# Hybrid state-space and attention block with adaptive modulation, prefill and decode

A Trainium2 kernel in Tile, and a series of changes to it. Each change is traced through the code, then its result is given.

Phases are written as Python generators that yield a cost estimate, and `run` interleaves a main stream with a side stream by a credit computed from those costs. `Weights` brings weight tiles into three `wr` slots with DMAs on the Sync queue, in the order in which `get` hands them out. TensorE accumulates in PSUM tiles of tags `d` and `s`, and VectorE, ScalarE and GpSimd do the elementwise work and the copies in SBUF. Tile derives the semaphores from tile accesses and gives each tag its slots in the order of first writes. `build` calls `_program` three times: once for the cost ratios, once for the weight order, and once for the kernel itself.

## The inputs

The reference program's inputs, by name, type and shape:

~~~text
x_prompt: float32 [1, 512, 1024]
x_sample: float32 [8, 1, 1024]
c_prompt: float32 [1, 1024]
c_sample: float32 [8, 1024]
cache_nsa_kv: float32 [20, 128, 4, 4, 64]
page_table: int32 [8, 2]
cache_win_kv: float32 [8, 256, 2, 4, 64]
state_ssm: float32 [8, 32, 64, 128]
state_ssm_conv: float32 [8, 3, 3072]
state_ffn_conv: float32 [8, 2, 5632]
ada_w: float32 [1024, 6144]
ada_b: float32 [6144]
norm1_w: float32 [1024]
norm2_w: float32 [1024]
final_norm_w: float32 [1024]
w_in: float32 [1024, 9808]
ssm_conv_w: float32 [4, 3072]
ssm_conv_b: float32 [3072]
ssm_dt_bias: float32 [32]
ssm_A_log: float32 [32]
ssm_D: float32 [32]
ssm_norm_w: float32 [2048]
cmp_pe_k: float32 [32, 64]
cmp_w1_k: float32 [32, 64, 128]
cmp_w2_k: float32 [128, 64]
cmp_pe_v: float32 [32, 64]
cmp_w1_v: float32 [32, 64, 128]
cmp_w2_v: float32 [128, 64]
w_ssm_out: float32 [2048, 1024]
w_att_out: float32 [1024, 1024]
w_out: float32 [1024, 1024]
ffn_w_up: float32 [1024, 5632]
ffn_conv_w: float32 [3, 5632]
ffn_conv_b: float32 [5632]
ffn_w_down: float32 [2816, 1024]
~~~

## The kernel

This version passes the check below. Parts that the changes do not touch are left out, as marked.

~~~python
import numpy as np
import concourse.bacc as bacc
import concourse.bass as bass
import concourse.tile as tile
from concourse import mybir
from concourse.bass_utils import run_bass_kernel_spmd
F32 = mybir.dt.float32
F32R = mybir.dt.float32r
BF16 = mybir.dt.bfloat16
I32 = mybir.dt.int32
AF = mybir.ActivationFunctionType
ALU = mybir.AluOpType
AX = mybir.AxisListType
PSUM = bass.MemoryType.PSUM
DRAM = bass.MemoryType.DRAM
P = 128
DM = 1024
SEQ = 512
NB = 8
T = SEQ + NB
KD = DM // P
NF = 22
NPAGE = 20
PAST = 256
EPS = 1e-6
NEG = -1e30
TINY = 1e-30
OFF = 252
N_KV = 4
Z0, XBC0, DT0, Q0, KV0, AG0, MG0 = 0, 2048, 5120, 5152, 6176, 7712, 7760
def _in_proj_tiles():
# ... lines 32 to 35 left out
    names = [("misc", 0)]
    tiles.append(misc)
    def add(name, cols):
        names.append(name)
        tiles.append(list(cols))
    for g in range(4):
        for t in range(4 * g, 4 * g + 4):
# ... lines 43 to 60 left out
TILE_NAMES, TILE_COLS = _in_proj_tiles()
TILE_INDEX = {n: i for i, n in enumerate(TILE_NAMES)}
CONST_SPEC = [
    ("ada_b", 48), ("n1w", 8), ("n2w", 8), ("fnw", 8), ("cw", 24 * 4), ("cb", 24), ("fw", 44 * 3), ("fb", 44),
    ("D", 16), ("snw", 16), ("dtb", 1), ("alog", 1), ("eps", 1), ("ident", P), ("sel9", 16), ("tri", P),
    ("negtri", P), ("mc_add", 4 * 32), ("mc_mul", 4 * 32), ("ms_blk", P), ("ms_new", 8), ("kvsel", 4), ("zero", 1),
    ("ones", P),
]
CONST_OFF = {}
_o = 0
for _n, _w in CONST_SPEC:
    CONST_OFF[_n] = (_o, _w)
    _o += _w
CONST_W = _o
PUSH = 1.3
F_CHUNKS = [(0, 8), (8, 8), (16, 6)]
def _feat(v):
    return np.ascontiguousarray(v.reshape(-1, P).T)
def _tiled(w):
    k, n = w.shape
    return np.ascontiguousarray(w.reshape(k // P, P, n // P, P).transpose(2, 1, 0, 3))
def _rope_tables():
    half = 8
    inv = (np.float32(500000.0) ** (-np.arange(half, dtype=np.float32) / np.float32(half))).astype(np.float32)
    pos = np.concatenate([np.arange(SEQ), np.full(NB, PAST)]).astype(np.float32)
    ang = (pos[None, :] * inv[:, None]).astype(np.float32)
    c, s = np.cos(ang).astype(np.float32), np.sin(ang).astype(np.float32)
# ... lines 88 to 116 left out
    def w1(w):
        return np.ascontiguousarray(w.reshape(2, 8, P, P).transpose(0, 2, 1, 3))
# ... lines 119 to 178 left out
OUT_SPEC = {
# ... lines 180 to 203 left out
class Weights:
    def __init__(self, nc, pool, jobs, order, raws=3, parts=2):
        self.nc, self.pool, self.jobs, self.raws, self.parts = nc, pool, jobs, raws, parts
        self.dry = order is None
# ... lines 208 to 211 left out
    def load(self):
        while self.loaded < len(self.order) and len(self.raw) < self.raws:
            i = self.loaded
            src, nk, _ = self.jobs[self.order[i]]
            t = self.pool.tile([P, 1024], F32, name=f"wr{i}", tag="wr", bufs=self.raws)
            self.nc.sync.dma_start(t[:, :nk * P], src)
            self.raw[i] = t
            self.loaded += 1
    def prepare(self):
# ... lines 221 to 228 left out
        if split:
            n = nk * P
            hi = self.pool.tile([P, 1024], F32R, name=f"wh{i}", tag="wh", bufs=self.parts)
            lo = self.pool.tile([P, 1024], F32R, name=f"wl{i}", tag="wl", bufs=self.parts)
# ... lines 233 to 242 left out
    def get(self, key):
        i = self.taken
        if self.dry:
            self.order.append(key)
        assert self.order[i] == key, (self.order[i], key)
        if self.ready <= i:
            self.prepare()
        assert self.ready > i
        self.taken += 1
        return self.out.pop(i)
    def drop(self, key):
        self.live.discard(key)
        for i in [i for i in self.raw if i < self.taken and self.order[i] == key]:
            del self.raw[i]
        self.prepare()
class Emit:
    def __init__(self, nc, tc, A, dump=None, order=None, plan=None):
        self.nc, self.tc, self.A = nc, tc, A
        self.order, self.plan, self.windows = order, plan, []
        self.dump = dump or (lambda name, ap: None)
        self.done = set()
        self.n = 0
    def t(self, pool, tag, shape, bufs=1, dt=F32):
        self.n += 1
        return pool.tile(list(shape), dt, name=f"{tag}_{self.n}", tag=tag, bufs=bufs)
    def ps_d(self):
        return self.t(self.ps, "d", [P, 1024], 2)
    def ps_s(self, tag="s"):
        return self.t(self.ps, tag, [P, 512], 4)
    def mm(self, out, l, r, start=True, stop=True):
        return self.nc.tensor.matmul(out, lhsT=l, rhs=r, start=start, stop=stop)
    def tt(self, out, a, b, op, eng=None):
        return (eng or self.nc.vector).tensor_tensor(out=out, in0=a, in1=b, op=op)
    def stt(self, out, a, s, b, op0, op1):
        return self.nc.vector.scalar_tensor_tensor(out=out, in0=a, scalar=s, in1=b, op0=op0, op1=op1)
    def ts(self, out, a, s1, s2=None, op0=ALU.mult, op1=None, eng=None):
        if s2 is None:
            return (eng or self.nc.vector).tensor_scalar(out=out, in0=a, scalar1=s1, scalar2=None, op0=op0)
        return (eng or self.nc.vector).tensor_scalar(out=out, in0=a, scalar1=s1, scalar2=s2, op0=op0, op1=op1)
    def act(self, out, a, func=AF.Copy, bias=None, scale=1.0, accum=None):
        kw = {}
        if bias is not None:
            kw["bias"] = bias
        if accum is not None:
            kw["accum_out"] = accum
        return self.nc.scalar.activation(out, a, func, scale=scale, **kw)
    def c(self, name, i=None, n=1):
        o, w = CONST_OFF[name]
        if i is None:
            return self.cst[:, o:o + w]
        return self.cst[:, o + i:o + i + n]
    @staticmethod
    def bc(ap, axis, n):
        u = ap.unsqueeze(axis)
        s = list(u.shape)
        s[axis] = n
        return u.to_broadcast(s)
    def need(self, flag):
        while flag not in self.done:
            yield None
    def run(self, main, side=None):
        w = len(self.windows)
        ratio = self.plan[w] * PUSH if self.plan else 1.0
        total = [0.0, 0.0]
        credit = 0.0
        alive = [main is not None, side is not None]
        def step(i):
            try:
                c = next((main, side)[i])
            except StopIteration:
                alive[i] = False
                return 0.0
            total[i] += c or 0.0
            return c
        while any(alive):
            c = step(0) if alive[0] else 0.0
            blocked = c is None
            assert not blocked or alive[1], "the main stream waits for nothing"
            credit += (c or 0.0) * ratio
            while alive[1] and (credit > 0 or blocked or not alive[0]):
                d = step(1)
                if d is None:
                    assert alive[0] and not blocked, "both streams wait"
                    break
                credit -= d
                if blocked:
                    break
            credit = max(credit, -20000.0)
        self.windows.append(total[1] / total[0] if total[0] else 1.0)
    def dense(self, key, w, nk, hi, lo, m=P):
        wh, wl = w
        d = self.ps_d()
        for k in range(nk):
            l = wh[:, k * P:k * P + m], wl[:, k * P:k * P + m]
            r = hi(k), lo(k)
            for j, (a, b) in enumerate(((0, 0), (0, 1), (1, 0))):
                for c0, t0, n in ((OFF, 0, 512 - OFF), (512, 512 - OFF, T - 512 + OFF)):
                    self.mm(d[:m, c0:c0 + n], l[a], r[b][:, t0:t0 + n], start=(k == 0 and j == 0),
                            stop=(k == nk - 1 and j == 2))
            if k == nk - 1 and key is not None:
                self.W.drop(key)
            yield 665.0
# ... lines 345 to 360 left out
    def ada(self, nb):
        d = self.ps_s()
        for kh in range(2):
            w = self.W.get(("ada", nb, kh))
            for k in range(4):
                q = k
                self.mm(d[32 * q:32 * q + 32, 0:256], self.sc[:, 4 * kh + k, :], w[:, k * 256:(k + 1) * 256],
                        start=(kh == 0), stop=(kh == 1))
            self.W.drop(("ada", nb, kh))
            yield 520.0
        s = self.t(self.cp, "adas", [P, 256], 1)
        self.act(s, d[:, 0:256])
        yield 0.0
        d2 = self.ps_s()
        for i in range(2):
            self.mm(d2[:, i * 16:(i + 1) * 16], s[:, i * P:(i + 1) * P], self.c("sel9"))
        self.tt(self.mod[:, 2 * nb:2 * nb + 2, :], d2[:, 0:32].rearrange("p (a b) -> p a b", a=2),
                self.bc(self.c("ada_b", 2 * nb, 2), 2, 16), ALU.add)
        yield 400.0
# ... lines 380 to 387 left out
    def phase_a(self):
        nc, A, cp = self.nc, self.A, self.cp
        with self.tc.tile_pool(name="pa", bufs=1) as pa:
# ... lines 391 to 456 left out
    def misc(self):
        nc, pb, cp = self.nc, self.pb, self.cp
        d = yield from self.in_tile(("misc", 0))
        S = lambda tag: self.t(pb, "S2", [P, T], 6)
# ... lines 461 to 535 left out
        for b in range(NB):
            nc.sync.dma_start(self.gates_s[16 * b:16 * b + 16, :], gs[b:b + 1, :].rearrange("o (j s) -> o j s", s=3))
        self.dump("dt", dt)
        self.dump("cs", cs)
        self.done.add("dt")
        yield 500.0
# ... lines 542 to 563 left out
    def group_in(self, g):
        pb = self.pb
        X = self.t(pb, "X", [P, 4, T], 2)
        BC = self.t(pb, "BC", [P, 2, T], 2)
# ... lines 568 to 573 left out
    def group_z(self, g):
        Z = self.t(self.pb, "Z", [P, 4, T], 1)
        self.Z[g] = Z
        for t in range(4):
            yield from self.z_tile(4 * g + t, Z[:, t, :])
        self.done.add(("z", g))
    def ssd(self, g):
        nc, pb = self.nc, self.pb
        yield from self.need("dt")
        hs = slice(8 * g, 8 * g + 8)
        cs, ex, prep = {}, {}, {}
        def load(c):
            cs[c] = self.t(pb, "csb", [P, 8, P], 1)
            nc.sync.dma_start(cs[c].rearrange("p r l -> p (r l)"),
                              self.dr_cs[g, c].rearrange("r l -> (r l)").partition_broadcast(P))
        def ahead(c):
            sl = slice(c * P, (c + 1) * P)
            csb = cs.pop(c)
            if c:
                ex[c] = self.t(pb, "csx", [P, 4, P], 2)
                for q in range(2):
                    nc.sync.dma_start(ex[c][64 * q:64 * q + 64],
                                      self.dr_cs[g, c].rearrange("(t q) l -> q t l", q=2)[q].partition_broadcast(64))
            px = self.ps_s()
            for t in range(4):
                nc.tensor.transpose(px[:, t * P:(t + 1) * P], X[:, t, sl], self.ident)
            pq = self.ps_s()
            nc.tensor.transpose(pq[:, 0:P], B[:, sl], self.ident)
            self.mm(pq[:, P:2 * P], B[:, sl], C[:, sl])
            dd = self.t(pb, "dd", [P, 2, 8], 2)
            self.tt(dd[:, 0, :], csb[:, :, P - 1], self.ncs[:, c, hs], ALU.add, nc.gpsimd)
            self.act(dd[:, 0, :], dd[:, 0, :], AF.Exp)
            self.act(dd[:, 1, :], csb[:, :, P - 1], AF.Exp)
            E = [self.t(pb, "E", [P, 4, P], 4) for _ in range(2)]
            for i in range(2):
                for r in range(4 * i, 4 * i + 4):
                    self.ts(E[i][:, r % 4, :], csb[:, r, :], self.ncs[:, c, 8 * g + r:8 * g + r + 1], 0.0, ALU.add, ALU.min)
                self.act(E[i], E[i], AF.Exp)
            if c < 3:
                load(c + 1)
            xdt = self.t(pb, "xdt", [P, 8, 64], 2)
            self.tt(xdt, px.rearrange("p (r d) -> p r d", r=8), self.bc(self.dtT[:, c, hs], 2, 64), ALU.mult)
            bt = self.t(pb, "bt", [P, P], 2)
            self.act(bt, pq[:, 0:P])
            cbm = self.t(pb, "cbm", [P, P], 1)
            self.tt(cbm, pq[:, P:2 * P], self.c("tri"), ALU.mult)
            xdd = self.t(pb, "xdd", [P, 8, 64], 2)
            self.tt(xdd, xdt, self.bc(dd[:, 0, :], 2, 64), ALU.mult, nc.gpsimd)
            for i in range(2):
                self.tt(E[i], E[i], self.bc(cbm, 1, 4), ALU.mult)
            prep[c] = E, dd, xdt, xdd, bt
        load(0)
        yield from self.need(("in", g))
        X, B, C = self.X[g], self.BC[g][:, 0, :], self.BC[g][:, 1, :]
        ahead(0)
        yield 4000.0
        H = None
        for c in range(4):
            sl = slice(c * P, (c + 1) * P)
            if c < 3:
                ahead(c + 1)
                yield 4000.0
            E, dd, xdt, xdd, bt = prep.pop(c)
            pst = self.ps_s()
            self.mm(pst, bt, xdd.rearrange("p r d -> p (r d)"))
            Hn = self.t(pb, "H", [P, 8, 64], 2)
            pst3 = pst.rearrange("p (r d) -> p r d", r=8)
            if c == 0:
                nc.vector.tensor_copy(Hn, pst3)
            else:
                self.tt(Hn, H, self.bc(dd[:, 1, :], 2, 64), ALU.mult, nc.gpsimd)
                self.tt(Hn, Hn, pst3, ALU.add)
            yield 1000.0
            py = self.ps_s()
            py = py.rearrange("p (t l) -> p t l", t=4)
            if c:
                self.act(ex[c], ex[c], AF.Exp)
                po = self.ps_s()
                po = po.rearrange("p (t l) -> p t l", t=4)
            for t in range(4):
                for q in range(2):
                    r = 2 * t + q
                    self.mm(py[64 * q:64 * q + 64, t, :], xdt[:, r, :], E[r // 4][:, r % 4, :])
                if c:
                    self.mm(po[:, t, :], H[:, 2 * t:2 * t + 2, :].rearrange("p r d -> p (r d)"), C[:, sl])
                yield 500.0
            H = Hn
# ... lines 661 to 664 left out
            yd = self.t(pb, "yd", [P, 4, P], 2)
            self.tt(yd, X[:, :, sl], self.bc(self.c("D", 4 * g, 4), 2, P), ALU.mult, nc.gpsimd)
            if c:
                e = ex.pop(c)
# ... lines 669 to 675 left out
    def gate(self, g, yd, sl):
        nc, pb = self.nc, self.pb
        n = sl.stop - sl.start
        Z, Y = self.Z[g], self.Y[g]
# ... lines 680 to 688 left out
    def ssm_step(self, g):
# ... lines 690 to 692 left out
        X, BC = self.X[g], self.BC[g]
# ... lines 694 to 710 left out
        st = {}
        def load(b):
            st[b] = self.t(pb, "st", [P, 4, P], 2)
            nc.sync.dma_start(st[b], self.A["sst"][g, b])
# ... lines 715 to 739 left out
    def y1(self, g):
        yield from self.need(("ssm", g))
        Y = self.Y[g]
        for j in range(4):
            w = self.W.get(("so", g, j))
            for i in range(2):
                n = 2 * j + i
                ww = tuple(v[:, i * 512:(i + 1) * 512] for v in w)
                d = yield from self.dense(("so", g, j) if i else None, ww, 4, lambda k: Y[:, 0, k, :], lambda k: Y[:, 1, k, :])
                if g == 0:
                    self.act(self.Y1[:, n, :], d[:, OFF:OFF + T])
                else:
                    self.tt(self.Y1[:, n, :], self.Y1[:, n, :], d[:, OFF:OFF + T], ALU.add)
        self.Y[g] = None
        self.done.add(("yfree", g + 1))
# ... lines 755 to 762 left out
    def cmp_tile(self, h):
        nc, pc = self.nc, self.pc
        d = yield from self.in_tile(("cmp", h))
        R = self.t(pc, "R", [P, T], 2)
# ... lines 767 to 769 left out
        for j in range(2):
            src = R[64 * j:64 * j + 64, 0:SEQ].rearrange("p (n s) -> p n s", s=2)
            for s in range(2):
                dst = self.KP[64 * s:64 * s + 64, j, h, 0:256]
                if s == j:
                    self.act(dst, src[:, :, s])
                else:
                    nc.gpsimd.tensor_copy(dst, src[:, :, s])
        self.done.add(("cmp", h))
    def setup_c(self):
        nc, A, pc = self.nc, self.A, self.pc
        self.ropet = self.t(self.mid, "rope", [P, 2, T])
        nc.sync.dma_start(self.ropet, A["rope"])
        pg = self.t(self.mid, "page", [P, 16], dt=I32)
        nc.sync.dma_start(pg, A["page"][0].partition_broadcast(P))
        io = self.t(self.mid, "iota", [P, 16], dt=I32)
        nc.gpsimd.iota(io, [[0, 16]], base=0, channel_multiplier=1)
        self.idx = self.t(self.mid, "idx", [P, 16], dt=I32)
        self.stt(self.idx, pg, P, io, ALU.mult, ALU.add)
        mid = self.mid
        self.kc_hi = self.t(mid, "kc_hi", [P, 4, 32], dt=F32R)
        self.kc_lo = self.t(mid, "kc_lo", [P, 4, 32], dt=F32R)
        self.kc_s = self.t(mid, "kc_s", [P, 2, P])
        self.vc = self.t(mid, "vc", [P, 4, 2, P])
        nc.gpsimd.memset(self.vc, 0.0)
        self.vc_s = self.t(mid, "vc_s", [P, 4, 64])
        self.qs = self.t(mid, "qs", [P, 2, 2, P])
        nc.gpsimd.memset(self.qs, 0.0)
        self.kn = self.t(mid, "kn", [P, 2, 2, NB])
        self.vn = self.t(mid, "vn", [NB, 2, 4, 64])
    def gather(self, out, src, i):
        self.nc.gpsimd.indirect_dma_start(out=out, out_offset=None, in_=src,
# ... lines 802 to 808 left out
        self.KS = self.t(pc, "KS", [P, 16, 2, 4, 64])
        for i in range(16):
            self.gather(self.KS[:, i].rearrange("p k h n -> p (k h n)"), A["pool_cmp"], i)
        self.w2k = self.t(pc, "w2k", [P, P])
        nc.sync.dma_start(self.w2k, A["w2k"])
        self.w2v = self.t(pc, "w2v", [P, 64])
        nc.sync.dma_start(self.w2v, A["w2v"])
    def compress_s(self, j):
        nc, pc = self.nc, self.pc
        if j == 0:
            yield 25000.0
        pb = self.ps_s(), self.ps_s()
        for half in range(2):
            w = self.W.get(("w1", j, half))
            o = pb[half].rearrange("p (h i n) -> p i h n", h=4, i=16)
            for i in range(8):
                self.mm(o, w[:, i * P:(i + 1) * P], self.KS[:, :, j, :, i:64:8], start=(i == 0), stop=(i == 7))
                yield 860.0
            self.W.drop(("w1", j, half))
        h1 = self.t(pc, "ch1", [P, 32, 16], 2)
        hs = self.t(pc, "chs", [P, 32, 16], 2)
        self.act(h1, pb[1].rearrange("p (x n) -> p x n", n=16))
        p0 = pb[0].rearrange("p (x n) -> p x n", n=16)
        nc.vector.tensor_copy(hs[:, :, 15:16], h1[:, :, 15:16])
        self.tt(hs[:, :, 0:15], p0[:, :, 0:15], h1[:, :, 1:16], ALU.add)
        self.HS[j] = hs
        yield 0.0
    def compress_p(self, j):
        nc, pc = self.nc, self.pc
        for h in range(4):
            yield from self.need(("cmp", h))
        pa = self.ps_s()
        pp = pa[:, 0:132].rearrange("p (h n) -> p h n", h=4)
        for half in range(2):
            w = self.W.get(("w1", j, half))
            for i in range(8):
                pr = half * 8 + i
                self.mm(pp, w[:, i * P:(i + 1) * P], self.KP[:, j, :, pr:pr + 257:8], start=(pr == 0), stop=(pr == 15))
                yield 220.0
            self.W.drop(("w1", j, half))
        hp = self.t(pc, "hp", [P, 2], 2)
        nc.vector.tensor_copy(hp[:, 0:1], pa[:, 32:33])
        self.ts(hp[:, 1:2], hp[:, 0:1], 0.5)
        tp = self.t(pc, "ctp", [P, 132], 1)
        up = self.t(pc, "cup", [P, 132], 1)
        self.act(tp, pa[:, 0:132], AF.Tanh, bias=hp[:, 1:2], scale=0.5)
        self.act(up, pa[:, 0:132], AF.Identity, bias=hp[:, 0:1])
        self.stt(up, tp, 1.0, up, ALU.add, ALU.mult)
        hs = self.HS[j]
        h1 = self.t(pc, "ch1", [P, 32, 16], 2)
        self.act(h1, hs, AF.Tanh, bias=hp[:, 1:2], scale=0.5)
        self.act(hs, hs, AF.Identity, bias=hp[:, 0:1])
        self.stt(hs, h1, 1.0, hs, ALU.add, ALU.mult)
        hsf = hs.rearrange("p x n -> p (x n)")
        yield 2000.0
        if j == 0:
            p1, p2 = self.ps_s(), self.ps_s()
            self.mm(p1[:, 0:132], self.w2k, up)
            self.mm(p2, self.w2k, hsf)
            src = p1[:, 0:132].rearrange("p (h n) -> p h n", h=4)[:, :, 0:32]
            self.act(self.kc_hi, src, scale=0.5)
            self.stt(self.kc_lo, src, 0.5, self.kc_hi, ALU.mult, ALU.subtract)
            for half in range(2):
                s2 = p2[64 * half:64 * half + 64, :].rearrange("p (a c x) -> p a c x", a=2, c=2)[:, :, half, :]
                self.act(self.kc_s[64 * half:64 * half + 64], s2, scale=0.5)
            yield 1080.0
        else:
            rep = self.t(pc, "crep", [P, 4, 4, 32], 1)
            for r in range(4):
                nc.gpsimd.tensor_copy(rep[:, :, r, :], up.rearrange("p (h n) -> p h n", h=4)[:, :, 0:32])
            p1 = self.ps_s()
            for h in range(4):
                self.mm(p1[:, h * 64:(h + 1) * 64], rep[:, h].rearrange("p r n -> p (r n)"), self.w2v)
                self.mm(p1[:, 256 + h * 64:256 + (h + 1) * 64], hsf[:, h * P:(h + 1) * P], self.w2v)
            for r in range(4):
                q = slice(32 * r, 32 * r + 32)
                self.act(self.vc[q, :, r // 2, 64 * (r % 2):64 * (r % 2) + 64],
                         p1[q, 0:256].rearrange("p (h d) -> p h d", h=4), scale=0.5)
            self.act(self.vc_s, p1[:, 256:512].rearrange("p (h d) -> p h d", h=4), scale=0.5)
            yield 1660.0
        self.done.add(("compress", j))
    def head_in(self, h):
        nc, pc = self.nc, self.pc
        self.Q[h] = []
        for j in (2 * h, 2 * h + 1):
            d = yield from self.in_tile(("q", j))
            R = self.t(pc, "R", [P, T], 2)
            self.rope(d, P, R)
            for q in range(2):
                head = 2 * j + q
                Qs = self.t(pc, "Q", [P, SEQ], 8, F32R)
                a, b = slice(64 * q, 64 * q + 64), slice(64 * (1 - q), 64 * (1 - q) + 64)
                self.act(Qs[a], R[a, 0:SEQ], scale=0.125)
                self.stt(Qs[b], R[a, 0:SEQ], 0.125, Qs[a], ALU.mult, ALU.subtract)
                self.Q[h].append(Qs)
                hh = 64 * (h % 2)
                dst = self.qs[hh:hh + 64].rearrange("p a c x -> p (a c x)")
                for par in range(2):
                    o = par * 256 + (h // 2) * P + par * 16 + head
                    self.ts(dst[:, o:o + 97:32], R[a, SEQ + par:T:2], 0.125, eng=nc.gpsimd)
        d = yield from self.in_tile(("k", h))
        R = self.t(pc, "R", [P, T], 2)
        self.rope(d, P, R)
        nc.sync.dma_start(self.A["o_kv"][3 * h + 1], R)
        K = self.t(pc, "K", [P, 4, SEQ], 2, F32R)
        self.K[h] = K
        for br in range(2):
            a, b = slice(64 * br, 64 * br + 64), slice(64 * (1 - br), 64 * (1 - br) + 64)
            r = R[a, 0:SEQ]
            self.act(K[a, 2 * br], r)
            self.act(K[b, 2 * br], r)
            self.tt(K[a, 2 * br + 1], r, K[a, 2 * br], ALU.subtract, nc.gpsimd)
            self.tt(K[b, 2 * br + 1], r, K[a, 2 * br], ALU.subtract)
            hh = 64 * (h % 2)
            nc.gpsimd.tensor_copy(self.kn[hh:hh + 64, br, h // 2, :], R[a, SEQ:T])
        d = yield from self.in_tile(("v", h))
        R = self.t(pc, "R", [P, T], 2)
        self.act(R, d[:, OFF:OFF + T])
        nc.sync.dma_start(self.A["o_kv"][3 * h + 2], R)
        yield 0.0
        pv = self.ps_s()
        for c in range(4):
            nc.tensor.transpose(pv[:, c * P:(c + 1) * P], R[:, c * P:(c + 1) * P], self.ident)
        V = self.t(pc, "V", [P, 4, P], 2)
        nc.vector.tensor_copy(V, pv.rearrange("p (c d) -> p c d", c=4))
        self.V[h] = V
        pn = self.ps_s()
        nc.tensor.transpose(pn[0:NB, 0:P], R[:, SEQ:T], self.ident)
        nc.vector.tensor_copy(self.vn[:, :, h, :], pn[0:NB, 0:P].rearrange("p (a d) -> p a d", a=2))
        yield 500.0
        self.done.add(("head", h))
    def attend(self, h):
# ... lines 941 to 943 left out
        Q, K, V = self.Q[h], self.K[h], self.V[h]
# ... lines 945 to 952 left out
        S = self.t(pc, "SC", [P, 4, 4, 32], 1)
# ... lines 954 to 972 left out
        PC = self.t(pc, "PC", [P, SEQ], 1)
# ... lines 974 to 978 left out
        def score(s):
# ... lines 980 to 991 left out
            hd = 4 * h + 2 * j + q
            self.ts(pr[:, 0:n], pr[:, 0:n], sm[:, 2:3], self.gates[:, c, 3 * hd + 1 + br:3 * hd + 2 + br], ALU.mult, ALU.mult)
            probs[s] = pr
        def flip(s):
            j, c, br, q = s
            n = (c + 1) * P
            pr = probs.pop(s)
            ps = self.ps_s()
            for k in range(c + 1):
                nc.tensor.transpose(ps[:, k * P:(k + 1) * P], pr[:, k * P:(k + 1) * P], self.ident)
            t = self.t(pc, "PT", [P, SEQ], 4)
            if q:
                self.act(t[:, 0:n], ps[:, 0:n])
            else:
                nc.vector.tensor_copy(t[:, 0:n], ps[:, 0:n])
            probs[s] = t
        def values(j, c, br):
            po = state[j]
            for k in range(c + 1):
                for q in range(2):
                    self.mm(po[64 * q:64 * q + 64, c * P:(c + 1) * P], V[:, k, 64 * br:64 * br + 64],
                            probs[(j, c, br, q)][:, k * P:(k + 1) * P], False, br == 1 and c == 3 and k == c)
            for q in range(2):
                probs.pop((j, c, br, q))
        for i in range(len(steps) + 2):
            cost = 0.0
            if i < len(steps):
                s = steps[i]
                if s[1] == 0 and s[2] == 0 and s[3] == 0:
                    state[s[0]] = self.ps_s()
                    self.mm(state[s[0]], self.vc[:, h, s[0], :], PC, True, False)
                    cost += 860
                score(s)
                cost += 60 + 2 * max(100, 53 * (s[1] + 1))
            if 1 <= i <= len(steps):
                s = steps[i - 1]
                flip(s)
                cost += 110 * (s[1] + 1)
            if i >= 2:
                s = steps[i - 2]
                if s[3] == 1:
                    values(*s[:3])
                    cost += 264 * (s[1] + 1)
                    if s[1] == 3 and s[2] == 1:
                        po = state.pop(s[0])
                        kt = 2 * h + s[0]
                        self.act(self.att_hi[:, kt, 0:SEQ], po)
                        self.tt(self.att_lo[:, kt, 0:SEQ], po, self.att_hi[:, kt, 0:SEQ], ALU.subtract)
            yield cost
        self.Q[h] = self.K[h] = self.V[h] = None
        self.done.add(("attend", h))
    def sample_attend(self):
        nc, A, pc = self.nc, self.A, self.pc
        for h in range(4):
            yield from self.need(("head", h))
        yield from self.need(("compress", 1))
        def load_k(b, br):
            t = self.t(pc, "P", [P, 2, 2, P], 3)
            if br == 0:
                for pg in range(2):
                    self.gather(t[:, pg].rearrange("p c n -> p (c n)"), A["pool_k"], 2 * b + pg)
            else:
                nc.sync.dma_start(t.rearrange("p c g n -> p (c g n)"), A["win_k"][b])
            return t
        def load_v(b, br):
            t = self.t(pc, "PT", [P, 2, 256], 4)
            if br == 0:
                for pg in range(2):
                    self.gather(t[:, pg], A["pool_v"], 2 * b + pg)
            else:
                nc.sync.dma_start(t.rearrange("p g n -> p (g n)"), A["win_v"][b])
            return t
        order = [(br, b) for br in (1, 0) for b in (0, 2, 4, 6, 1, 3, 5, 7)]
        def ahead(load, n):
            q = []
            for i in range(len(order) + n):
                if i < len(order):
                    q.append(load(order[i][1], order[i][0]))
                if i >= n:
                    yield q.pop(0)
        W = PAST + NB
        sm = self.t(pc, "ssm", [P, 3, 4])
        S = []
        keys = ahead(load_k, 2)
        for i, (br, b) in enumerate(order):
            if i % 8 == 0:
                ps = self.ps_s()
            t = next(keys)
            par, qd = b % 2, b // 2
            for c in range(2):
                if br == 0:
                    rhs = t[:, :, c, :]
                else:
                    rhs = t.rearrange("p c g n -> p (c g n)")[:, c * 256:(c + 1) * 256]
                self.mm(ps[32 * qd:32 * qd + 32, 0:PAST], self.qs[:, par, c, 32 * qd:32 * qd + 32], rhs,
                        start=(par == 0 and c == 0), stop=(par == 1 and c == 1))
            if i % 8 == 7:
                s = self.t(pc, "Q", [P, W], 8)
                self.act(s[:, 0:PAST], ps[:, 0:PAST])
                S.insert(0, (s, W))
            yield 1500.0
        vals = ahead(load_v, 3)
        v = next(vals)
        pcs = self.ps_s()
        i = 0
        for c in range(2):
            for par in range(2):
                self.mm(pcs[:, 0:P], self.qs[:, par, c, :], self.kc_s[:, c, :], start=(i == 0), stop=(i == 3))
                i += 1
        for br in range(2):
            i = 0
            for c in range(2):
                for par in range(2):
                    self.mm(pcs[:, P + 8 * br:P + 8 * br + 8], self.qs[:, par, c, :], self.kn[:, br, c, :],
                            start=(i == 0), stop=(i == 3))
                    i += 1
            self.tt(S[br][0][:, PAST:W], pcs[:, P + 8 * br:P + 8 * br + 8], self.c("ms_new"), ALU.add)
        s = self.t(pc, "SC", [P, P], 1)
        self.tt(s, pcs[:, 0:P], self.c("ms_blk"), ALU.add)
        S.append((s, P))
        yield 2400.0
        for i, (s, n) in enumerate(S):
            nc.vector.tensor_reduce(sm[:, i, 0:1], s, AX.X, ALU.max, negate=True)
            self.act(s, s, AF.Exp, bias=sm[:, i, 0:1], accum=sm[:, i, 1:2])
            nc.vector.reciprocal(sm[:, i, 2:3], sm[:, i, 1:2])
            br = (1, 2, 0)[i]
            self.ts(s, s, sm[:, i, 2:3], self.gates_s[:, br:br + 1], ALU.mult, ALU.mult)
        yield 0.0
        TR = []
        sT = self.t(pc, "K", [P, 2, 2, 2, P], 2)
        nc.gpsimd.memset(sT, 0.0)
        for br in range(2):
            s = S[br][0]
            p = self.ps_s()
            for k in range(2):
                nc.tensor.transpose(p[:, k * P:(k + 1) * P], s[:, k * P:(k + 1) * P], self.ident)
            nc.tensor.transpose(p[0:NB, 256:384], s[:, PAST:W], self.ident)
            t = [sT[:, br, par] for par in range(2)]
            for par in range(2):
                for k in range(2):
                    dst = t[par][:, k, :].rearrange("p (q z) -> p q z", q=4)[:, :, 16 * par:16 * par + 16]
                    src = p[:, k * P:(k + 1) * P].rearrange("p (q z) -> p q z", q=4)[:, :, 16 * par:16 * par + 16]
                    self.act(dst, src)
            tn = self.t(pc, "sTn", [NB, P], 2)
            self.act(tn, p[0:NB, 256:384])
            TR.append((t, tn))
        p = self.ps_s()
        nc.tensor.transpose(p[:, 0:P], S[2][0], self.ident)
        tc_ = self.t(pc, "PC", [P, P], 1)
        self.act(tc_, p[:, 0:P])
        yield 800.0
        po = self.ps_s()
        self.mm(po[:, 0:256], tc_, self.vc_s.rearrange("p h d -> p (h d)"), True, False)
        for br in range(2):
            self.mm(po[:, 0:256], TR[br][1], self.vn[:, br].rearrange("p h d -> p (h d)"), False, False)
        for i, (br, b) in enumerate(order):
            v = next(vals) if i else v
            par, qd = b % 2, b // 2
            for k in range(2):
                self.mm(po[32 * qd:32 * qd + 32, 0:256], TR[br][0][par][:, k, 32 * qd:32 * qd + 32], v[:, k, :],
                        False, br == 0 and par == 1 and k == 1)
            yield 1500.0
        o = self.t(pc, "SC", [P, 4, 64])
        self.tt(o, po[:, 0:256].rearrange("p (h d) -> p h d", h=4), self.bc(self.c("kvsel"), 2, 64), ALU.mult)
        y = self.t(pc, "sy", [P, 64])
        nc.vector.tensor_reduce(y, o.rearrange("p h d -> p d h"), AX.X, ALU.add)
        yield 0.0
        pt = self.ps_s()
        nc.tensor.transpose(pt[0:64, 0:P], y, self.ident)
        v = pt[0:64, 0:P].rearrange("p (b j q) -> p q j b", b=NB, q=2)
        for q in range(2):
            a = slice(64 * q, 64 * q + 64)
            self.act(self.att_hi[a, :, SEQ:T], v[:, q])
            self.tt(self.att_lo[a, :, SEQ:T], v[:, q], self.att_hi[a, :, SEQ:T], ALU.subtract)
        self.done.add("sample")
        yield 100.0
    def gate1(self, ns):
        for n in ns:
            d = yield from self.in_tile(("g1", n))
            th = self.t(self.pc, "S2", [P, T], 2)
            self.act(th, d[:, OFF:OFF + T], AF.Tanh, scale=0.5)
            self.tt(self.Y1[:, n, :], self.Y1[:, n, :], self.rs, ALU.mult)
            self.stt(self.Y1[:, n, :], th, 1.0, self.Y1[:, n, :], ALU.add, ALU.mult)
    def gate2(self):
        g = self.t(self.pc, "K", [P, 4, T], 2)
        self.G2 = [g[:, n, :] for n in range(4)] + [self.t(self.pc, "Q", [P, T], 8) for n in range(4)]
        for n in range(KD):
            d = yield from self.in_tile(("g2", n))
            self.act(self.G2[n], d[:, OFF:OFF + T], AF.Tanh, scale=0.5)
    def ssm_rstd(self):
        d = self.ps_d()
        self.colsum(d, self.SQ, True, True)
        self.rs = self.SQ
        self.rstd(d[:, OFF:OFF + T], 2048, self.rs)
# ... lines 1186 to 1203 left out
    def resid(self, x, n, d, gt, sq):
        pe = self.pe
        p = d[:, OFF:OFF + T]
        self.stt(x[:, n, 0:SEQ], p[:, 0:SEQ], gt[:, n, 0:1], x[:, n, 0:SEQ], ALU.mult, ALU.add)
        tmp = self.t(pe, "rt", [P, NB], 2)
        self.tt(tmp, p[:, SEQ:T], gt[:, n, 1:9], ALU.mult)
        self.tt(x[:, n, SEQ:T], x[:, n, SEQ:T], tmp, ALU.add)
# ... lines 1211 to 1319 left out
    def jobs(self):
        A = self.A
        J = {}
# ... lines 1323 to 1330 left out
        for j, nm in enumerate(("w1k", "w1v")):
            for half in range(2):
                J["w1", j, half] = A[nm][half].rearrange("p k n -> p (k n)"), 8, False
        for key, nm, n in (("ao", "w_ao", KD), ("out", "w_out", KD), ("up", "w_up", 2 * NF)):
            for i in range(n):
# ... lines 1336 to 1340 left out
    def emit(self):
        nc, tc, A = self.nc, self.tc, self.A
        self.X, self.BC, self.Z, self.Y, self.Q, self.K, self.V, self.F, self.HS = ({} for _ in range(9))
        def seq(*gens):
            for g in gens:
                yield from g
        def mix(*gens):
            acc = [[0.0, i, g] for i, g in enumerate(gens)]
            while acc:
                acc.sort(key=lambda v: v[:2])
                for v in list(acc):
                    try:
                        c = next(v[2])
                    except StopIteration:
                        acc.remove(v)
                        break
                    if c is not None:
                        v[0] += c
                        yield c
                        break
                else:
                    yield None
        with tc.tile_pool(name="cp", bufs=1) as self.cp, tc.tile_pool(name="ps", bufs=1, space=PSUM) as self.ps, \
                tc.tile_pool(name="dr", bufs=1, space=DRAM) as self.dr:
            self.W = Weights(nc, self.cp, self.jobs(), self.order)
            self.setup()
            self.phase_a()
            with tc.tile_pool(name="pb", bufs=1, reuse_waits="tile") as self.pb:
                self.setup_b()
                self.done.add(("yfree", 0))
                def ada(a, b):
                    return seq(*[self.ada(nb) for nb in range(a, b)])
                def scan(g):
                    return mix(self.ssd(g), self.ssm_step(g))
                self.run(seq(self.misc(), self.group_in(0)), ada(8, 11))
                nc.sync.dma_start(A["o_wins"], A["win_rows"][:, 1:PAST, :])
                self.run(seq(self.group_z(0), self.group_in(1)), mix(scan(0), ada(11, 15)))
                self.run(seq(self.group_z(1), self.y1(0), self.group_in(2)), mix(scan(1), ada(15, 19)))
                self.run(seq(self.group_z(2), self.y1(1), self.group_in(3)), mix(scan(2), ada(19, 23)))
                self.run(seq(self.group_z(3), self.y1(2)), mix(scan(3), ada(23, 24)))
                nc.sync.dma_start(A["o_conv"], self.convo)
            with tc.tile_pool(name="mid", bufs=1, reuse_waits="tile") as self.mid:
                with tc.tile_pool(name="pc0", bufs=1, reuse_waits="tile") as self.pc:
                    self.setup_c()
                    self.setup_cmp()
                    self.run(seq(*[self.cmp_tile(h) for h in range(4)], self.y1(3)),
                             seq(self.compress_s(0), self.compress_s(1), self.compress_p(0), self.compress_p(1)))
                    self.ssm_rstd()
                    self.dump("Y1", self.Y1)
                with tc.tile_pool(name="mid2", bufs=1, reuse_waits="tile") as self.mid2:
                    with tc.tile_pool(name="pc1", bufs=1, reuse_waits="tile") as self.pc:
                        self.att_hi = self.t(self.cp, "S16", [P, KD, T], 4, F32R)
                        self.att_lo = self.t(self.mid2, "M16", [P, KD, T], 1, F32R)
                        self.run(self.head_in(0))
                        self.run(seq(self.head_in(1), self.gate1(range(0, 2))), self.attend(0))
                        self.run(seq(self.head_in(2), self.gate1(range(2, 4))), self.attend(1))
                        self.run(seq(self.head_in(3), self.gate1(range(4, 6))), self.attend(2))
                        self.run(seq(self.gate1(range(6, 8)), self.gate2()), seq(self.attend(3), self.sample_attend()))
                        self.run(self.merge())
                    with tc.tile_pool(name="pe", bufs=1, reuse_waits="tile") as self.pe:
                        self.x2 = self.t(self.pe, "x2", [P, KD, T])
                        nc.sync.dma_start(self.x2, A["xT"])
                        self.run(self.out_proj())
                        self.norm2()
                        self.dump("x2", self.x2)
                        with tc.tile_pool(name="pf", bufs=1, reuse_waits="tile") as self.pf:
                            self.setup_f()
                            for ci in range(len(F_CHUNKS)):
                                self.run(self.ffn_up(ci))
                                self.run(self.ffn_down(ci))
                            nc.sync.dma_start(A["o_ffn"], self.ffno)
                            self.final()
def _program(nc, shapes, dump=None, order=None, plan=None):
    A = {}
    for n, (s, d) in shapes.items():
        A[n] = nc.dram_tensor(n, s, mybir.dt.from_np(np.dtype(d)), kind="ExternalInput").ap()
    for n, s in OUT_SPEC.items():
        A[n] = nc.dram_tensor(n, s, F32, kind="ExternalOutput").ap()
    with tile.TileContext(nc) as tc:
        e = Emit(nc, tc, A, dump and dump(nc), order, plan)
        e.emit()
    return e.W.order, e.windows
def build(nc, shapes, dump=None):
    def scratch():
        return bacc.Bacc("TRN2", target_bir_lowering=False, num_devices=1)
    _, plan = _program(scratch(), shapes)
    order, _ = _program(scratch(), shapes, plan=plan)
    _program(nc, shapes, dump, order, plan)
def kernel(**inputs):
    arrays = layout({k: np.asarray(v) for k, v in inputs.items()})
    nc = bacc.Bacc("TRN2", target_bir_lowering=False, num_devices=1)
    build(nc, {n: (a.shape, a.dtype) for n, a in arrays.items()})
    r = run_bass_kernel_spmd(nc, [arrays], core_ids=[0])
    return unlayout(r.results[0])
~~~

## The check

Each version is built for the chip and then run in the instruction-level simulator with its race detector on. The run must end, and the outputs must be finite and agree with the reference within bounds. A version can fail by a data race (a PSUM bank conflict among them), a semaphore race, a deadlock, NaN or inf, wrong values, a read of memory that it has not written, or a refusal by the build. The simulator fills memory that was never written with NaN and refuses most reads of bytes that still belong to an earlier tile. Tile gives a tile its slot at its first write; tiles of one tag take their slots in the order in which the code first writes them, while other ready work may be reordered; a deadlock over slots is found when the kernel is built.

## Change 1, to the kernel above

This one passes the check and is taken as given; a later change starts from it.

~~~diff
--- before.py
+++ after.py
@@ -72,7 +72,6 @@
     CONST_OFF[_n] = (_o, _w)
     _o += _w
 CONST_W = _o
-PUSH = 1.3
 F_CHUNKS = [(0, 8), (8, 8), (16, 6)]
 def _feat(v):
     return np.ascontiguousarray(v.reshape(-1, P).T)
@@ -302,7 +301,7 @@
             yield None
     def run(self, main, side=None):
         w = len(self.windows)
-        ratio = self.plan[w] * PUSH if self.plan else 1.0
+        ratio = self.plan[w] if self.plan else 1.0
         total = [0.0, 0.0]
         credit = 0.0
         alive = [main is not None, side is not None]
@@ -815,8 +814,6 @@
         nc.sync.dma_start(self.w2v, A["w2v"])
     def compress_s(self, j):
         nc, pc = self.nc, self.pc
-        if j == 0:
-            yield 25000.0
         pb = self.ps_s(), self.ps_s()
         for half in range(2):
             w = self.W.get(("w1", j, half))
@@ -1045,6 +1042,7 @@
         for h in range(4):
             yield from self.need(("head", h))
         yield from self.need(("compress", 1))
+        KT, sc, n_k = {}, {}, PAST
         def load_k(b, br):
             t = self.t(pc, "P", [P, 2, 2, P], 3)
             if br == 0:
@@ -1061,37 +1059,23 @@
             else:
                 nc.sync.dma_start(t.rearrange("p g n -> p (g n)"), A["win_v"][b])
             return t
-        order = [(br, b) for br in (1, 0) for b in (0, 2, 4, 6, 1, 3, 5, 7)]
-        def ahead(load, n):
-            q = []
-            for i in range(len(order) + n):
-                if i < len(order):
-                    q.append(load(order[i][1], order[i][0]))
-                if i >= n:
-                    yield q.pop(0)
-        W = PAST + NB
-        sm = self.t(pc, "ssm", [P, 3, 4])
-        S = []
-        keys = ahead(load_k, 2)
+        order = [(br, b) for br in range(2) for b in (0, 2, 4, 6, 1, 3, 5, 7)]
+        PT = {}
+        pss = [self.ps_s(), self.ps_s()]
+        nxt = load_k(order[0][1], order[0][0])
         for i, (br, b) in enumerate(order):
-            if i % 8 == 0:
-                ps = self.ps_s()
-            t = next(keys)
+            t = nxt
+            if i + 1 < len(order):
+                nxt = load_k(order[i + 1][1], order[i + 1][0])
             par, qd = b % 2, b // 2
             for c in range(2):
                 if br == 0:
                     rhs = t[:, :, c, :]
                 else:
                     rhs = t.rearrange("p c g n -> p (c g n)")[:, c * 256:(c + 1) * 256]
-                self.mm(ps[32 * qd:32 * qd + 32, 0:PAST], self.qs[:, par, c, 32 * qd:32 * qd + 32], rhs,
+                self.mm(pss[br][32 * qd:32 * qd + 32, 0:PAST], self.qs[:, par, c, 32 * qd:32 * qd + 32], rhs,
                         start=(par == 0 and c == 0), stop=(par == 1 and c == 1))
-            if i % 8 == 7:
-                s = self.t(pc, "Q", [P, W], 8)
-                self.act(s[:, 0:PAST], ps[:, 0:PAST])
-                S.insert(0, (s, W))
-            yield 1500.0
-        vals = ahead(load_v, 3)
-        v = next(vals)
+            yield 260.0
         pcs = self.ps_s()
         i = 0
         for c in range(2):
@@ -1105,11 +1089,18 @@
                     self.mm(pcs[:, P + 8 * br:P + 8 * br + 8], self.qs[:, par, c, :], self.kn[:, br, c, :],
                             start=(i == 0), stop=(i == 3))
                     i += 1
-            self.tt(S[br][0][:, PAST:W], pcs[:, P + 8 * br:P + 8 * br + 8], self.c("ms_new"), ALU.add)
+        yield 2400.0
+        W = PAST + NB
+        sm = self.t(pc, "ssm", [P, 3, 4])
+        S = []
+        for br in range(2):
+            s = self.t(pc, "Q", [P, W], 8)
+            self.act(s[:, 0:PAST], pss[br][:, 0:PAST])
+            self.tt(s[:, PAST:W], pcs[:, P + 8 * br:P + 8 * br + 8], self.c("ms_new"), ALU.add)
+            S.append((s, W))
         s = self.t(pc, "SC", [P, P], 1)
         self.tt(s, pcs[:, 0:P], self.c("ms_blk"), ALU.add)
         S.append((s, P))
-        yield 2400.0
         for i, (s, n) in enumerate(S):
             nc.vector.tensor_reduce(sm[:, i, 0:1], s, AX.X, ALU.max, negate=True)
             self.act(s, s, AF.Exp, bias=sm[:, i, 0:1], accum=sm[:, i, 1:2])
@@ -1144,13 +1135,16 @@
         self.mm(po[:, 0:256], tc_, self.vc_s.rearrange("p h d -> p (h d)"), True, False)
         for br in range(2):
             self.mm(po[:, 0:256], TR[br][1], self.vn[:, br].rearrange("p h d -> p (h d)"), False, False)
+        nxt = load_v(order[0][1], order[0][0])
         for i, (br, b) in enumerate(order):
-            v = next(vals) if i else v
+            v = nxt
+            if i + 1 < len(order):
+                nxt = load_v(order[i + 1][1], order[i + 1][0])
             par, qd = b % 2, b // 2
             for k in range(2):
                 self.mm(po[32 * qd:32 * qd + 32, 0:256], TR[br][0][par][:, k, 32 * qd:32 * qd + 32], v[:, k, :],
-                        False, br == 0 and par == 1 and k == 1)
-            yield 1500.0
+                        False, br == 1 and par == 1 and k == 1)
+            yield 260.0
         o = self.t(pc, "SC", [P, 4, 64])
         self.tt(o, po[:, 0:256].rearrange("p (h d) -> p h d", h=4), self.bc(self.c("kvsel"), 2, 64), ALU.mult)
         y = self.t(pc, "sy", [P, 64])
@@ -1417,8 +1411,9 @@
     for n, s in OUT_SPEC.items():
         A[n] = nc.dram_tensor(n, s, F32, kind="ExternalOutput").ap()
     with tile.TileContext(nc) as tc:
-        e = Emit(nc, tc, A, dump and dump(nc), order, plan)
-        e.emit()
+        with tc.manual_schedule():
+            e = Emit(nc, tc, A, dump and dump(nc), order, plan)
+            e.emit()
     return e.W.order, e.windows
 def build(nc, shapes, dump=None):
     def scratch():
~~~

## Change 2, to the kernel above

~~~diff
--- before.py
+++ after.py
@@ -1109,7 +1109,6 @@
         s = self.t(pc, "SC", [P, P], 1)
         self.tt(s, pcs[:, 0:P], self.c("ms_blk"), ALU.add)
         S.append((s, P))
-        yield 2400.0
         for i, (s, n) in enumerate(S):
             nc.vector.tensor_reduce(sm[:, i, 0:1], s, AX.X, ALU.max, negate=True)
             self.act(s, s, AF.Exp, bias=sm[:, i, 0:1], accum=sm[:, i, 1:2])
~~~

The change removes the `yield 2400.0` that separated the last score addition from the softmax loop in `sample_attend`. Two things are to be checked: whether the shifted interleaving with `gate2` still gives every tile of tags `K` and `Q` a slot, and whether the cost totals that `run` keeps in `windows` still lead to a weight order that `Weights.get` accepts in the final build.

Tag `K` has two slots. `head_in(2)` and `head_in(3)` filled them, and the last attention window adds two claims: `g` in `gate2` and `sT` in `sample_attend`. `attend(2)` ended in the window before, because `run` returns only with both streams exhausted. `attend(3)` stands ahead of `sT` in `seq(self.attend(3), self.sample_attend())` and reads nothing of `gate2`. Tag `Q` has eight slots, four per head, and gets six claims: four from `gate2`, two of `[P, W]`. The first four take head 2's slots, the last two wait only for `attend(3)`. Either interleaving therefore finds its slots.

The yield wrote no instruction. Its 2400 leaves `total[1]`, so `plan` changes for this window. The second `_program` call records `order` under that `plan`, and the third receives the same `plan` and that `order`. `run` decides from yields, `plan` and `done`, which agree in both calls, and `sample_attend` calls no `W.get`. `assert self.order[i] == key` therefore holds, and the score addition still precedes its softmax through the tile `s`.

Verdict: it passes the check.

Result: the version passed the check.

## Change 3, to the kernel above

~~~diff
--- before.py
+++ after.py
@@ -815,8 +815,6 @@
         nc.sync.dma_start(self.w2v, A["w2v"])
     def compress_s(self, j):
         nc, pc = self.nc, self.pc
-        if j == 0:
-            yield 25000.0
         pb = self.ps_s(), self.ps_s()
         for half in range(2):
             w = self.W.get(("w1", j, half))
~~~

The change removes the `yield 25000.0` with which `compress_s(0)` held back its start, so its matmuls are emitted earlier among those of `cmp_tile` and `y1`. Two things are to be checked: whether the earlier claims on `wr` and `s` slots leave no circular wait with the main stream, and whether every matmul that reads `KS` waits for the gathers that fill it.

`load` writes a `wr` tile only while `len(self.raw) < self.raws`, with `raws=3`. `compress_s` and `compress_p` drop each `("w1", j, half)` before the next `get`, `y1` drops each `("so", g, j)` likewise, and `dense` drops its key at the last `k`. Two streams thus hold at most two taken weights, and a `wr` slot is left for the next key.

Of four `s` slots `compress_s` claims two, and `self.act(h1, pb[1]...` and the addition on `p0` read them out before `compress_s(1)` claims again. Its matmuls read only `w` and `self.KS`, no result of the main stream, whose `dense` accumulates in tag `d`. `compress_p` waits for `("cmp", h)` before `pa = self.ps_s()`, holding no `s` slot. No circle forms.

`setup_cmp` writes sixteen gathers into `self.KS[:, i]` before `run` starts. Each matmul reads all sixteen pages, so Tile gives it waits on those DMAs; the Trainium skill's DMA page says the full semaphore increment means landed data. The gathers need `idx`, made without TensorE. The yield carried no ordering.

Verdict: it passes the check.

Result: the version passed the check.

## Change 4, on top of change 1

~~~diff
--- before.py
+++ after.py
@@ -608,6 +608,8 @@
                 for r in range(4 * i, 4 * i + 4):
                     self.ts(E[i][:, r % 4, :], csb[:, r, :], self.ncs[:, c, 8 * g + r:8 * g + r + 1], 0.0, ALU.add, ALU.min)
                 self.act(E[i], E[i], AF.Exp)
+            if c:
+                self.act(ex[c], ex[c], AF.Exp)
             if c < 3:
                 load(c + 1)
             xdt = self.t(pb, "xdt", [P, 8, 64], 2)
~~~

The change adds an in-place `AF.Exp` activation on `ex[c]` inside `ahead`, after the activations on `E`, for every chunk but the first. Two things are to be checked: whether each `ex[c]` goes through `AF.Exp` exactly once between its DMAs and its use after `ex.pop(c)`, and whether the two `csx` slots keep `ex[c]` intact from `ahead(c)` until that use.

`ahead(c)` fills `ex[c]` by two DMAs from `self.dr_cs` and now writes `self.act(ex[c], ex[c], AF.Exp)` in place. It is called at the head of iteration c - 1. Iteration c keeps its own `self.act(ex[c], ex[c], AF.Exp)` under `if c:`, ahead of `e = ex.pop(c)`. Both act on the same tile, and Tile orders them, so chunks 1, 2 and 3 go through the function twice. With y the wanted exponential, `e` holds exp(y), which is at least 1 + y for any y. No element keeps its value.

At the head of iteration c, `ahead(c + 1)` claims a `csx` slot while `ex[c]` holds the other. `ex[c - 1]` was popped in the iteration before, so two slots suffice and `ex[c]` is not overwritten. The contents are intact but doubly exponentiated.

The states `Hn` take their decay from `dd[:, 1, :]` and stay right. The decay factors handed on through `e` for sequence positions 128 to 511 are wrong in every group, and so is the sequence output built from them.

Verdict: it gives wrong values.

Result: the version gave wrong values.

~~~text
output 0 (1, 512, 1024): relative error 5.724e-02 (under 2e-2 is asked for); farthest at (0, 401, 477): 1.0590976476669312 for 0.0892670527100563
output 1 (8, 1, 1024): relative error 2.098e-06 (under 2e-2 is asked for); farthest at (7, 0, 131): -4.231729507446289 for -4.231756687164307
output 2 (1, 512, 4, 4, 64): relative error 4.186e-07 (under 2e-2 is asked for); farthest at (0, 95, 3, 1, 33): 3.2801191806793213 for 3.2801220417022705
output 3 (8, 1, 4, 4, 64): relative error 4.708e-07 (under 2e-2 is asked for); farthest at (2, 0, 0, 1, 29): -2.9667015075683594 for -2.9666976928710938
output 4 (1, 256, 2, 4, 64): relative error 4.190e-07 (under 2e-2 is asked for); farthest at (0, 35, 1, 3, 19): -1.7277361154556274 for -1.727738618850708
[cut]
~~~
